# A change to a kernel

A Trainium2 kernel in Tile. Each change is traced through the code before it is run; then its result is given, and at the end why.

## The inputs

From the reference program:

~~~python
D_MODEL = 1024
BATCH = 1
SEQ = 1024
DEPTH = 1
N_MEM = 256
D_MIX = D_MODEL
ML_HEADS = 4
ML_DH = D_MIX // 2 // ML_HEADS
ML_W = ML_HEADS * ML_DH
ML_CHUNK = 64
CONV_W = 4
FX_HEADS = 8
FX_DH = (D_MIX - ML_W) // FX_HEADS
FX_W = FX_HEADS * FX_DH
Q_BLOCK = 128
X_HEADS = 4
X_DH = D_MODEL // X_HEADS
D_FF = 4 * D_MODEL
EPS = 1e-6
IN_SIZES = (2 * ML_W, ML_W, ML_W, ML_HEADS, ML_HEADS, FX_W, FX_W, FX_W, FX_HEADS)
IN_COLS = 4 * ML_W + 2 * ML_HEADS + 3 * FX_W + FX_HEADS
kernel_name = "hymba_mlstm_fox_hybrid"
_drawn_inputs = setup_inputs
def setup_inputs(seed: int = 0) -> dict:
    key = jax.random.key(seed)
    ks = jax.random.split(key, 24)
    f32 = jnp.float32
    def w(k, shape, fan_in):
        return jax.random.normal(k, shape, f32) * (fan_in ** -0.5)
    def gain(k, shape):
        return 1.0 + 0.1 * jax.random.normal(k, shape, f32)
    def small(k, shape):
        return 0.01 * jax.random.normal(k, shape, f32)
    return {
        "x": jax.random.normal(ks[0], (BATCH, SEQ, D_MODEL), f32),
        "mem": jax.random.normal(ks[1], (BATCH, N_MEM, D_MODEL), f32),
        "ln1": gain(ks[2], (DEPTH, D_MODEL)),
        "w_in": w(ks[3], (DEPTH, D_MODEL, IN_COLS), D_MODEL),
        "ml_conv_w": w(ks[4], (DEPTH, CONV_W, 2 * ML_W), CONV_W),
        "ml_conv_b": small(ks[5], (DEPTH, 2 * ML_W)),
        "ml_b_i": small(ks[6], (DEPTH, ML_HEADS)),
        "ml_b_f": 3.0 + 0.1 * jax.random.normal(ks[7], (DEPTH, ML_HEADS), f32),
        "ml_norm": gain(ks[8], (DEPTH, ML_W)),
        "fx_b_f": 3.0 + 0.1 * jax.random.normal(ks[9], (DEPTH, FX_HEADS), f32),
        "w_out": w(ks[10], (DEPTH, D_MIX, D_MODEL), D_MIX),
        "ln_x": gain(ks[11], (DEPTH, D_MODEL)),
        "ln_mem": gain(ks[12], (DEPTH, D_MODEL)),
        "w_xq": w(ks[13], (DEPTH, D_MODEL, D_MODEL), D_MODEL),
        "w_xkv": w(ks[14], (DEPTH, D_MODEL, 2 * D_MODEL), D_MODEL),
        "w_xo": w(ks[15], (DEPTH, D_MODEL, D_MODEL), D_MODEL),
        "ln2": gain(ks[16], (DEPTH, D_MODEL)),
        "w_ff1": w(ks[17], (DEPTH, D_MODEL, D_FF), D_MODEL),
        "w_ff2": w(ks[18], (DEPTH, D_FF, D_MODEL), D_FF),
        "ln_f": gain(ks[19], (D_MODEL,)),
    }
def setup_inputs(seed=0):
    import zlib
    import numpy as np
    out = dict(_drawn_inputs(seed))
    spreads = {}
    factors = {'ml_conv_b': 8.0,
     'ml_b_i': 64.0,
     'ml_b_f': 30.192,
     'fx_b_f': 31.696,
     'ln_x': 5.23,
     'ln_mem': 3.704}
    for name, (base, spread) in spreads.items():
        noise = np.random.default_rng([zlib.crc32(name.encode()), seed]).standard_normal(out[name].shape)
        drawn = base * np.exp(spread * noise) if base else spread * noise
        out[name] = __import__('jax').numpy.asarray(drawn.astype(out[name].dtype))
    for name, factor in factors.items():
        out[name] = (out[name] * factor).astype(out[name].dtype)
    return out
~~~

## The kernel

This version passes the check below.

~~~python
from contextlib import ExitStack
import numpy as np
import concourse.bass as bass
import concourse.tile as tile
from concourse import mybir
from concourse._compat import with_exitstack
F32 = mybir.dt.float32
F32R = mybir.dt.float32r
AF = mybir.ActivationFunctionType
ALU = mybir.AluOpType
PSUM = bass.MemoryType.PSUM
DRAM = bass.MemoryType.DRAM
P = 128
T = 1024
TH = 512
D = 1024
KT = D // P
NM = 256
MLH = 4
FXH = 8
FXD = 64
XH = 4
DFF = 4096
EPS = 1e-6
BIG = 1e30
def log1p_poly(degree=11):
    n = 400
    t = np.cos(np.pi * (np.arange(n) + 0.5) / n)
    x = (t + 1) / 2
    c = np.polynomial.chebyshev.Chebyshev.fit(x, np.log1p(x) / x, degree - 1, domain=[0, 1])
    return [float(v) for v in c.convert(kind=np.polynomial.Polynomial).coef[::-1]]
@with_exitstack
def hybrid_layer(ctx: ExitStack, tc: tile.TileContext, a: dict, out: bass.AP):
    nc = tc.nc
    v, s, g = nc.vector, nc.scalar, nc.gpsimd
    pool = ctx.enter_context(tc.tile_pool(name="sb", bufs=1))
    psum = ctx.enter_context(tc.tile_pool(name="ps", bufs=1, space=PSUM))
    dram = ctx.enter_context(tc.tile_pool(name="dr", bufs=1, space=DRAM))
    count = [0]
    def name(tag):
        count[0] += 1
        return f"{tag}_{count[0]}"
    def sb(tag, shape, bufs, dt=F32):
        return pool.tile(shape, dt, tag=tag, name=name(tag), bufs=bufs)
    def act(dt=F32R):
        return sb("act", [P, 8, TH], 6, dt)
    BUFS = dict(a=1, b=2, c=2, d=2, e=2, f=2, p=2, y=1)
    def w4(shape=(P, 1024), dt=F32):
        t = sb("w4", [P, 1024], 9, dt)[: shape[0]]
        return t.rearrange("p (a b) -> p a b", b=shape[2]) if len(shape) == 3 else t
    def z4():
        return sb("z4", [P, T + 3], 2)
    def w2(tag, n=512, dt=F32, p=P):
        return sb("r_" + tag, [P, 512], BUFS[tag], dt)[:p, :n]
    def col(tag, n=1, bufs=3):
        return sb("c_" + tag, [P, 8], bufs)[:, :n]
    def ps_tile(tag, bufs, width=512):
        return psum.tile([P, width], F32, tag=tag, name=name(tag), bufs=bufs)
    def sc():
        return ps_tile("sc", 2, 1024)
    def tp():
        return ps_tile("tp", 2)
    def ov_():
        return ps_tile("ov", 1)
    turn = [0]
    banks = ["mm", "tp", "tp"]
    def mm():
        turn[0] += 1
        tag = banks[turn[0] % len(banks)]
        return ps_tile(tag, 1 if tag == "mm" else 2)
    def const(n, shape, dt=F32):
        return pool.tile(shape, dt, tag=n, name=n, bufs=1)
    load = nc.sync.dma_start
    ones = const("ones", [P, 1])
    g.memset(ones, 1.0)
    ident = const("ident", [P, P])
    g.memset(ident, 1.0)
    g.affine_select(out=ident, in_=ident, pattern=[[-1, P]], compare_op=ALU.is_equal, fill=0.0, base=0, channel_multiplier=1)
    BF16 = mybir.dt.bfloat16
    identb = const("identb", [P, P], BF16)
    v.tensor_copy(identb, ident)
    causal = const("causal", [P, P], BF16)
    g.memset(causal, 0.0)
    g.affine_select(out=causal, in_=causal, pattern=[[-1, P]], compare_op=ALU.is_ge, fill=-BIG, base=0, channel_multiplier=1)
    half = const("half", [P, 8])
    g.memset(half, -0.5)
    vec = const("vec", [P, a["vec"].shape[1]])
    def split(hi, lo, src, scale=None):
        if scale is None:
            s.activation(hi, src, AF.Copy)
            v.tensor_tensor(out=lo, in0=src, in1=hi.bitcast(F32), op=ALU.subtract)
        else:
            s.activation(hi, src, AF.Copy, scale=scale)
            v.scalar_tensor_tensor(out=lo, in0=src, scalar=scale, in1=hi.bitcast(F32), op0=ALU.mult, op1=ALU.subtract)
    aid = [v]
    spare = {}
    def rotate(*tags):
        spare[tags] = spare.get(tags, -1) + 1
        return w2(tags[spare[tags] % len(tags)])
    def weights(src):
        raw = sb("wr", [P, 1024], 2)
        load(raw, src)
        hi = sb("wh", [P, 1024], 3, F32R)
        lo = sb("wl", [P, 1024], 3, F32R)
        s.activation(hi, raw, AF.Copy)
        aid[0].tensor_tensor(out=lo, in0=raw, in1=hi.bitcast(F32), op=ALU.subtract)
        return hi, lo
    def mm3(ps, w, x, first, last):
        nc.tensor.matmul(ps, w[1], x[0], start=first, stop=False)
        nc.tensor.matmul(ps, w[0], x[1], start=False, stop=False)
        nc.tensor.matmul(ps, w[0], x[0], start=False, stop=last)
    def both(pair, f):
        return f(pair[0]), f(pair[1])
    def rsqrt_cols(out_, sums, scale, n):
        var = col("var", n)
        v.tensor_scalar(out=var, in0=sums, scalar1=scale, scalar2=EPS, op0=ALU.mult, op1=ALU.add)
        y = col("y", n)
        g.tensor_tensor(out=y, in0=var, in1=half[:, :n], op=ALU.pow)
        t = col("t", n)
        v.tensor_tensor(out=t, in0=y, in1=y, op=ALU.mult)
        v.tensor_tensor(out=t, in0=t, in1=var, op=ALU.mult)
        v.tensor_scalar(out=t, in0=t, scalar1=-0.5, scalar2=1.5, op0=ALU.mult, op1=ALU.add)
        v.tensor_tensor(out=out_, in0=y, in1=t, op=ALU.mult)
    def spread(ps, cols, n):
        for t in range(n):
            nc.tensor.matmul(ps[:, t * P : (t + 1) * P], cols[:, t : t + 1].broadcast_to([P, P]), ident, start=True, stop=True)
    def sum_cols(ps, src, n):
        for t in range(n):
            nc.tensor.matmul(ps[:, t : t + 1], src[:, t * P : (t + 1) * P], ones, start=True, stop=True)
    def square_sum(acc, x, first):
        sq = acc if first else w2("c")
        s.activation(sq, x, AF.Square)
        if not first:
            v.tensor_tensor(out=acc, in0=sq, in1=acc, op=ALU.add)
    def rsqrt_row(acc, r, nt, parts=1):
        ps = ov_()
        for t in range(nt):
            for e in range(parts):
                at = (e * nt + t) * P
                nc.tensor.matmul(ps[:, t : t + 1], acc[:, at : at + P], ones, start=e == 0, stop=e == parts - 1)
        rsqrt_cols(r, ps[:, :nt], 1.0 / D, nt)
        rb = ov_()
        spread(rb, r, nt)
        return rb[:, : nt * P]
    def norm_spread(x):
        acc = w2("b")
        for k in range(KT):
            square_sum(acc, x[:, k], k == 0)
        return rsqrt_row(acc, col("r", 4), 4)
    def norm_split(x, gain, hi, lo):
        rb = norm_spread(x)
        for k in range(KT):
            h = w2("f")
            v.scalar_tensor_tensor(out=h, in0=x[:, k], scalar=vec[:, gain + k : gain + k + 1], in1=rb, op0=ALU.mult, op1=ALU.mult)
            split(hi[:, k], lo[:, k], h)
    row = const("row", [P, T])
    rcol = const("rcol", [P, 8])
    def proj(w, x, tiles, kn=KT, order=None, into=None):
        wv = both(w, lambda t: t.rearrange("p (k c) -> p k c", k=kn))
        for half, n in order or [(hf, n) for n in range(tiles) for hf in range(2)]:
            ps = mm() if into is None else into
            for k in range(kn):
                mm3(ps, both(wv, lambda t: t[:, k, n * P : (n + 1) * P]), both(x[half], lambda t: t[:, k]), k == 0, k == kn - 1)
            yield n, half, ps
    VEC = {}
    at = 0
    for n_, w_ in (("ln1", 8), ("ln_x", 8), ("ln_mem", 8), ("ln2", 8), ("ln_f", 8), ("conv_w", 32), ("conv_b", 8), ("ml_norm", 4), ("b_i", 1), ("b_f", 1)):
        VEC[n_] = at
        at += w_
    load(vec, a["vec"])
    kxd = dram.tile([XH, P, 2, 2, NM], F32, name="kxd")
    vxd = dram.tile([XH, P, 2, 2, NM], F32, name="vxd")
    hmd = dram.tile([P, 2, KT, NM], F32, name="hmd")
    row_m = const("row_m", [P, NM])
    rcol_m = const("rcol_m", [P, 2])
    def mem_prepare():
        acc = w2("b")
        for i in range(KT // 2):
            raw = w2("f")
            load(raw.rearrange("p (k c) -> p k c", k=2), a["mem"][:, 2 * i : 2 * i + 2])
            square_sum(acc, raw, i == 0)
            hi = w2("p", dt=F32R)
            for e in range(2):
                c = slice(e * NM, e * NM + NM)
                gain = vec[:, VEC["ln_mem"] + 2 * i + e :][:, 0:1]
                split(hi[:, c], raw[:, c].bitcast(F32R), raw[:, c], gain)
            for p_, t in enumerate((hi.bitcast(F32), raw)):
                load(hmd[:, p_, 2 * i : 2 * i + 2], t.rearrange("p (k c) -> p k c", k=2))
        s.activation(row_m, rsqrt_row(acc, rcol_m, 2, 2), AF.Copy)
    def mem_keys(hm, n):
        w = both(weights(a["w_xk"][n]), lambda t: t.rearrange("p (k c) -> p k c", k=KT))
        ps = mm()
        for k in range(KT):
            mm3(ps[:, :NM], both(w, lambda t: t[:, k]), (hm[:, 0, k], hm[:, 1, k]), k == 0, k == KT - 1)
        lo = w2("p", NM)
        with tc.high_priority():
            v.tensor_tensor(out=lo, in0=ps[:, :NM], in1=row_m, op=ALU.mult)
        hi = w2("p", NM, F32R)
        split(hi, lo.bitcast(F32R), lo)
        load(kxd[n // 2, :, 0, n % 2], hi.bitcast(F32))
        load(kxd[n // 2, :, 1, n % 2], lo)
    def mem_values(hm, hd):
        ws = [both(weights(a["w_xv"][hd, i]), lambda t: t.rearrange("p (k c) -> p k c", k=4)) for i in range(2)]
        for t in range(2):
            ps = mm()[:, :NM]
            for k in range(KT):
                x = (hm[:, 0, k, t * P : (t + 1) * P], hm[:, 1, k, t * P : (t + 1) * P])
                mm3(ps, x, both(ws[k // 4], lambda z: z[:, k % 4]), k == 0, k == KT - 1)
            o = w2("p", dt=F32R).rearrange("p (e c) -> p e c", e=2)
            with tc.high_priority():
                split(o[:, 0], o[:, 1], ps, rcol_m[:, t : t + 1])
            load(vxd[hd, :, :, t], o.bitcast(F32))
    wg_raw = z4()[:, : KT * 16].rearrange("p (k c) -> p k c", k=KT)
    load(wg_raw, a["w_gate"])
    xs = [act(F32), act(F32)]
    h = [(act(), act()), (act(), act())]
    for hf in range(2):
        for k in range(KT):
            load(xs[hf][:, k], a["x"][:, k, hf * TH : hf * TH + TH])
    for hf in range(2):
        acc = w2("b")
        for k in range(KT):
            split(h[hf][0][:, k], h[hf][1][:, k], xs[hf][:, k], vec[:, VEC["ln1"] + k :][:, 0:1])
            square_sum(acc, xs[hf][:, k], k == 0)
        s.activation(row[:, hf * TH : hf * TH + TH], rsqrt_row(acc, rcol[:, 4 * hf : 4 * hf + 4], 4), AF.Copy)
    GW = 12
    wg = w4((P, KT, P), F32R)
    g.memset(wg.bitcast(F32), 0.0)
    for src, dst in ((slice(0, 4), 0), (slice(4, 16), 64)):
        n_ = src.stop - src.start
        split(wg[:, :, dst : dst + n_], wg[:, :, dst + 32 : dst + 32 + n_], wg_raw[:, :, src])
    lf = w4((GW, T))
    ii = w4((GW, T))
    for hf in range(2):
        ps = mm()
        for k in range(KT):
            for p_ in (1, 0):
                nc.tensor.matmul(ps, wg[:, k], h[hf][p_][:, k], start=k == 0 and p_ == 1, stop=k == KT - 1 and p_ == 0)
        sl = slice(hf * TH, hf * TH + TH)
        for dst, q, b in ((ii, 0, "b_i"), (lf, 64, "b_f")):
            t = w2("c", p=GW)
            s.activation(t, ps[q + 32 : q + 32 + GW], AF.Copy)
            v.tensor_tensor(out=t, in0=ps[q : q + GW], in1=t, op=ALU.add)
            v.tensor_tensor(out=t, in0=t, in1=row[:GW, sl], op=ALU.mult)
            v.tensor_scalar(out=dst[:, sl], in0=t, scalar1=vec[0:GW, VEC[b] : VEC[b] + 1], scalar2=None, op0=ALU.add)
    e = w4((GW, T))
    s.activation(e, lf, AF.Abs)
    s.activation(e, e, AF.Exp, scale=-1.0)
    poly = log1p_poly()
    q = w4((GW, T))
    v.tensor_scalar(out=q, in0=e, scalar1=poly[0], scalar2=poly[1], op0=ALU.mult, op1=ALU.add)
    v.tensor_tensor(out=q, in0=q, in1=e, op=ALU.mult)
    for c in poly[2:]:
        v.scalar_tensor_tensor(out=q, in0=q, scalar=c, in1=e, op0=ALU.add, op1=ALU.mult)
    v.scalar_tensor_tensor(out=lf, in0=lf, scalar=0.0, in1=q, op0=ALU.min, op1=ALU.subtract)
    on = w4((GW, T))
    g.memset(on, 1.0)
    cum = e
    v.tensor_tensor_scan(out=cum, data0=on, data1=lf, initial=0.0, op0=ALU.mult, op1=ALU.add)
    rel = q
    v.tensor_tensor(out=rel, in0=ii, in1=cum, op=ALU.subtract)
    run = ii
    v.tensor_tensor_scan(out=run[0:MLH], data0=rel[0:MLH], data1=rel[0:MLH], initial=0.0, op0=ALU.max, op1=ALU.max)
    top = lf
    v.tensor_tensor(out=top[0:MLH], in0=cum[0:MLH], in1=run[0:MLH], op=ALU.add)
    neg = on
    v.tensor_scalar(out=neg[0:MLH], in0=run[0:MLH], scalar1=-1.0, scalar2=None, op0=ALU.mult)
    rows = dram.tile([MLH, T], F32, name="rows")
    load(rows, neg[0:MLH])
    gcol = const("gcol", [P, 8, MLH])
    emc = const("emc", [P, 8, MLH])
    for dst, src in ((gcol, rel), (emc, top)):
        tps = ov_()
        for j in range(8):
            nc.tensor.transpose(tps[:, j * MLH : (j + 1) * MLH], src[0:MLH, j * P : (j + 1) * P], ident[:MLH, :MLH])
        s.activation(dst.rearrange("p a b -> p (a b)"), tps[:, : 8 * MLH], AF.Copy if dst is gcol else AF.Exp, scale=1.0 if dst is gcol else -1.0)
    decay = dram.tile([2, 2, GW, T], F32, name="decay")
    cut = (w4(dt=F32R)[:GW], w4(dt=F32R)[:GW])
    for sign in range(2):
        split(cut[0], cut[1], cum, 1.0 - 2.0 * sign)
        for p_ in range(2):
            load(decay[sign, p_], cut[p_].bitcast(F32))
    def token_major(w_src, sink):
        for c in range(2):
            ws = [both(weights(w_src[c, i]), lambda t: t.rearrange("p (k c) -> p k c", k=4)) for i in range(2)]
            for t in range(8):
                hf, tt = divmod(t, 4)
                ps = mm()[:, 0:256]
                for k in range(KT):
                    x = both(h[hf], lambda z: z[:, k, tt * P : (tt + 1) * P])
                    mm3(ps, x, both(ws[k // 4], lambda z: z[:, k % 4]), k == 0, k == KT - 1)
                sink(t, c, ps)
    def conv_silu(n, hi, lo):
        w = weights(a["w_in"][n])
        z = z4()
        g.memset(z[:, 0:3], 0.0)
        for _, hf, ps in proj(w, h, 1):
            v.tensor_tensor(out=z[:, 3 + hf * TH : 3 + hf * TH + TH], in0=ps, in1=row[:, hf * TH : hf * TH + TH], op=ALU.mult)
        y = z4()[:, :T]
        cw = VEC["conv_w"] + 4 * n
        v.tensor_scalar(out=y, in0=z[:, 0:T], scalar1=vec[:, cw : cw + 1], scalar2=vec[:, VEC["conv_b"] + n : VEC["conv_b"] + n + 1], op0=ALU.mult, op1=ALU.add)
        for j in range(1, 4):
            v.scalar_tensor_tensor(out=y, in0=z[:, j : j + T], scalar=vec[:, cw + j : cw + j + 1], in1=y, op0=ALU.mult, op1=ALU.add)
        t = z[:, 0:T]
        s.activation(t, y, AF.Tanh, scale=0.5)
        v.scalar_tensor_tensor(out=y, in0=t, scalar=1.0, in1=y, op0=ALU.add, op1=ALU.mult)
        split(hi, lo, y, 0.5)
    mix = dram.tile([2, 2, P, KT, TH], F32, name="mix")
    mv = (act(), act())
    def mv_sink(t, c, ps):
        split(mv[0][:, t, c * 256 : c * 256 + 256], mv[1][:, t, c * 256 : c * 256 + 256], ps, rcol[:, t : t + 1])
    def ml_head(hd, q, k, og):
        fac = col("fac", 8)
        nums = []
        dens = col("dens", 8)
        sqs = col("sqs", 8)
        for hf in range(2):
            nmb = w2("a")
            load(nmb, rows[hd : hd + 1, hf * TH : hf * TH + TH].broadcast_to([P, TH]))
            num = ov_()
            acc = w2("b")
            last = 4 * hf + 3
            for j in range(last + 1):
                d0 = max(0, j - 4 * hf)
                c0 = min(d0 * P, 256)
                if j % 2 == 0:
                    spp = sc()
                sp = spp[:, j % 2 * 512 : j % 2 * 512 + 512]
                ks = both(k, lambda z: z[:, j * P : (j + 1) * P])
                mm3(sp[:, c0:], ks, both(q, lambda z: z[:, hf * TH + c0 : hf * TH + TH]), True, True)
                wt = acc if j == 0 else w2("c")
                s.activation(wt[:, c0:], nmb[:, c0:], AF.Exp, bias=gcol[:, j, hd : hd + 1])
                if j >= 4 * hf:
                    n_ = d0 * P + P - c0
                    g.affine_select(out=wt[:, c0 : c0 + n_], in_=wt[:, c0 : c0 + n_], pattern=[[1, n_]], compare_op=ALU.is_ge, fill=0.0, base=c0 - d0 * P, channel_multiplier=-1)
                v.scalar_tensor_tensor(out=wt[:, c0:], in0=sp[:, c0:], scalar=float(P) ** -0.5, in1=wt[:, c0:], op0=ALU.mult, op1=ALU.mult)
                wh, wl = w2("d", dt=F32R), w2("e", dt=F32R)
                split(wh[:, c0:], wl[:, c0:], wt[:, c0:])
                if j:
                    g.tensor_tensor(out=acc[:, c0:], in0=wt[:, c0:], in1=acc[:, c0:], op=ALU.add)
                mm3(num[:, c0:], both(mv, lambda z: z[:, j, hd * P : (hd + 1) * P]), (wh[:, c0:], wl[:, c0:]), j == 0, j == last)
            nsb = w2("f")
            s.activation(nsb, num, AF.Copy)
            sq = w2("c")
            s.activation(sq, num, AF.Square)
            ps = sc()
            sum_cols(ps[:, 0:4], acc, 4)
            sum_cols(ps[:, 4:8], sq, 4)
            s.activation(dens[:, 4 * hf : 4 * hf + 4], ps[:, 0:4], AF.Abs)
            v.tensor_copy(sqs[:, 4 * hf : 4 * hf + 4], ps[:, 4:8])
            nums.append(nsb)
        v.tensor_tensor(out=dens, in0=dens, in1=emc[:, :, hd], op=ALU.max)
        rd = col("rd", 8)
        v.reciprocal(rd, dens)
        v.tensor_tensor(out=sqs, in0=sqs, in1=rd, op=ALU.mult)
        v.tensor_tensor(out=sqs, in0=sqs, in1=rd, op=ALU.mult)
        rsqrt_cols(fac, sqs, 1.0 / P, 8)
        v.tensor_tensor(out=fac, in0=fac, in1=rd, op=ALU.mult)
        for hf in range(2):
            fb = sc()[:, :TH]
            spread(fb, fac[:, 4 * hf : 4 * hf + 4], 4)
            y = nums[hf]
            v.scalar_tensor_tensor(out=y, in0=y, scalar=vec[:, VEC["ml_norm"] + hd : VEC["ml_norm"] + hd + 1], in1=fb, op0=ALU.mult, op1=ALU.mult)
            v.scalar_tensor_tensor(out=y, in0=og[:, hf * TH : hf * TH + TH], scalar=1.0, in1=y, op0=ALU.add, op1=ALU.mult)
            yh, yl = w2("y", dt=F32R), y.bitcast(F32R)
            split(yh, yl, y, 0.5)
            load(mix[hf, 0, :, hd], yh.bitcast(F32))
            load(mix[hf, 1, :, hd], yl.bitcast(F32))
    fqk = dram.tile([2, 2, 4, P, T], F32, name="fqk")
    def fx_project(which, n):
        w = weights(a["w_in"][12 + 4 * which + n])
        for _, hf, ps in proj(w, h, 1):
            lo = w2("p")
            v.scalar_tensor_tensor(out=lo, in0=ps, scalar=1.0 if which else FXD ** -0.5, in1=row[:, hf * TH : hf * TH + TH], op0=ALU.mult, op1=ALU.mult)
            hi = w2("p", dt=F32R)
            split(hi, lo.bitcast(F32R), lo)
            load(fqk[which, 0, n, :, hf * TH : hf * TH + TH], hi.bitcast(F32))
            load(fqk[which, 1, n, :, hf * TH : hf * TH + TH], lo)
    fvd = dram.tile([8, P, 2, 512], F32, name="fvd")
    def fv_sink(t, c, ps):
        o = w2("p", dt=F32R).rearrange("p (h c) -> p h c", h=4)
        split(o[:, :, 0:FXD], o[:, :, FXD:], ps.rearrange("p (h c) -> p h c", h=4), rcol[:, t : t + 1])
        load(fvd[t, :, c], o.rearrange("p h c -> p (h c)").bitcast(F32))
    def ml_project(hd):
        q = (w4(dt=F32R), w4(dt=F32R))
        k = (w4(dt=F32R), w4(dt=F32R))
        conv_silu(hd, *q)
        conv_silu(MLH + hd, *k)
        og = w4()
        for _, hf, ps in proj(weights(a["w_in"][8 + hd]), h, 1):
            o = og[:, hf * TH : hf * TH + TH]
            v.tensor_tensor(out=o, in0=ps, in1=row[:, hf * TH : hf * TH + TH], op=ALU.mult)
            s.activation(o, o, AF.Tanh, scale=0.5)
        return q, k, og
    token_major(a["w_mv"], mv_sink)
    mem_prepare()
    ready = ml_project(0)
    for hd in range(MLH):
        ml_head(hd, *ready)
        if hd < MLH - 1:
            ready = ml_project(hd + 1)
        else:
            token_major(a["w_fv"], fv_sink)
        fx_project(0, hd)
        fx_project(1, hd)
    fv = []
    for t in range(8):
        o = w4(dt=F32R)
        load(o.bitcast(F32), fvd[t].rearrange("p a b -> p (a b)"))
        fv.append(o.rearrange("p (h c) -> p h c", h=FXH))
    stacks = []
    for _ in range(2):
        t = act().rearrange("p a b -> p (a b)").rearrange("p (i c) -> p i c", i=4)
        g.memset(t[0:FXD, 2:4].bitcast(F32), 0.0)
        g.memset(t[32:34, 2].bitcast(F32), 1.0)
        g.memset(t[0:2, 3].bitcast(F32), 1.0)
        stacks.append(t)
    def fx_load(hd):
        n, e = divmod(hd, 2)
        hs = stacks[hd % 2]
        rng = slice(e * FXD, e * FXD + FXD)
        lo_, up = slice(0, FXD), slice(FXD, P)
        for rows_, i, which, part in ((lo_, 0, 0, 0), (up, 0, 0, 1), (lo_, 1, 1, 0), (up, 1, 1, 0), (up, 2, 0, 0), (up, 3, 1, 1)):
            load(hs[rows_, i].bitcast(F32), fqk[which, part, n, rng, :])
        for at_, i, sign in ((0, 2, 0), (32, 3, 1)):
            load(hs[at_ : at_ + 2, i].bitcast(F32), decay[sign, :, MLH + hd, :])
    def fx_scores(hd, hf):
        qs, kh, qs2, kl = (stacks[hd % 2][:, i] for i in range(4))
        pt = act(F32).rearrange("p a b -> p (a b)").rearrange("p (i c) -> p i c", i=4)
        for d in range(4):
            i = 4 * hf + d
            wid = (i + 1) * P
            it = slice(i * P, (i + 1) * P)
            mx, den, rden = col("mx"), col("den"), col("rden")
            sp = sc()
            for c0 in range(0, wid, 512):
                c1 = min(c0 + 512, wid)
                c2 = max(c1, c0 + 256)
                nc.tensor.matmul(sp[:, c0:c2], qs2[:, it], kl[:, c0:c2], start=True, stop=False)
                nc.tensor.matmul(sp[:, c0:c2], qs[:, it], kh[:, c0:c2], start=False, stop=c1 < wid)
            nc.tensor.matmul(sp[:, wid - P : wid], identb, causal, start=False, stop=True)
            v.tensor_reduce(out=mx, in_=sp[:, :wid], axis=mybir.AxisListType.X, op=ALU.max, negate=True)
            s.activation(pt[:, d, :wid], sp[:, :wid], AF.Exp, bias=mx, accum_out=den)
            v.reciprocal(rden, den)
            g.tensor_scalar(out=pt[:, d, :wid], in0=pt[:, d, :wid], scalar1=rden, scalar2=1.0, op0=ALU.mult, op1=ALU.mult)
        return pt
    def fx_values(hd, hf, pt, om):
        rng = slice(hd % 2 * FXD, hd % 2 * FXD + FXD)
        last = 4 * hf + 3
        ov = ov_()
        for j in range(last + 1):
            d0 = max(0, j - 4 * hf)
            c0 = min(d0 * P, 256)
            ps = tp()
            for d in range(d0, 4):
                nc.tensor.transpose(ps[:, d * P : (d + 1) * P], pt[:, d, j * P : (j + 1) * P], ident)
            ph, pl = w2("d", dt=F32R), w2("e", dt=F32R)
            if d0 == 3:
                g.memset(ph[:, 256:384].bitcast(F32), 0.0)
                g.memset(pl[:, 256:384].bitcast(F32), 0.0)
            split(ph[:, d0 * P :], pl[:, d0 * P :], ps[:, d0 * P :])
            vt = fv[j][:, hd]
            nc.tensor.matmul(ov[:, c0:], vt, pl[:, c0:], start=j == 0, stop=False)
            nc.tensor.matmul(ov[:, c0:], vt, ph[:, c0:], start=False, stop=j == last)
        t = w2("c")
        s.activation(t[0:FXD], ov[FXD:], AF.Copy)
        v.tensor_tensor(out=om[hf][rng], in0=ov[0:FXD], in1=t[0:FXD], op=ALU.add)
    x1d = dram.tile([2, P, KT, TH], F32, name="x1d")
    def mix_load(k0, hf):
        t = act().rearrange("p (e k) c -> p e k c", e=2)
        for p_ in range(2):
            load(t[:, p_].bitcast(F32), mix[hf, p_, :, k0 : k0 + 4])
        return t[:, 0], t[:, 1]
    def out_proj(part, src, hf, sink):
        for c in range(4):
            w = both(weights(a["w_out"][part, c]), lambda t: t.rearrange("p (k c) -> p k c", k=4))
            for e in range(2):
                ps = mm()
                for k in range(4):
                    mm3(ps, both(w, lambda t: t[:, k, e * P : (e + 1) * P]), both(src, lambda t: t[:, k]), k == 0, k == 3)
                sink(2 * c + e, hf, ps)
    def half_sink(n, hf, ps):
        t = rotate("p", "a")
        load(t, a["x"][:, n, hf * TH : hf * TH + TH])
        with tc.high_priority():
            v.tensor_tensor(out=t, in0=ps, in1=t, op=ALU.add)
        load(x1d[hf, :, n], t)
    hm = act().rearrange("p a b -> p (a b)").rearrange("p (e k c) -> p e k c", e=2, k=KT)
    load(hm.bitcast(F32), hmd)
    mix_ml = [mix_load(0, 0)]
    banks[:] = ["mm"]
    fx_load(0)
    fx_load(1)
    MIXB = (6, 0)
    groups = [(hd, hf) for hd in range(FXH) for hf in range(2)]
    pts = {groups[0]: fx_scores(*groups[0])}
    for at, (hd, hf) in enumerate(groups):
        if at + 1 < len(groups):
            pts[groups[at + 1]] = fx_scores(*groups[at + 1])
        if hf and hd + 2 < FXH:
            fx_load(hd + 2)
        if (hd, hf) == MIXB:
            mix_ml.append(mix_load(0, 1))
        if hd % 2 == 0 and hf == 0:
            om = [w2("f"), w2("f")]
        fx_values(hd, hf, pts.pop((hd, hf)), om)
        if hd % 2:
            hi, lo = w2("y", dt=F32R), om[hf].bitcast(F32R)
            split(hi, lo, om[hf])
            load(mix[hf, 0, :, MLH + hd // 2], hi.bitcast(F32))
            load(mix[hf, 1, :, MLH + hd // 2], lo.bitcast(F32))
    aid[0] = g
    for n in range(8):
        mem_keys(hm, n)
    for n in range(XH):
        mem_values(hm, n)
    out_proj(0, mix_ml[0], 0, half_sink)
    out_proj(0, mix_ml[1], 1, half_sink)
    aid[0] = v
    banks[:] = ["mm", "tp", "tp"]
    mix_fx = [mix_load(MLH, hf) for hf in range(2)]
    h2 = []
    for hf in range(2):
        hi, lo = act(), act()
        acc = w2("b")
        def full_sink(n, hf, ps):
            t = rotate("p", "d", "e")
            load(t, x1d[hf, :, n])
            v.tensor_tensor(out=t, in0=ps, in1=t, op=ALU.add)
            load(x1d[hf, :, n], t)
            split(hi[:, n], lo[:, n], t, vec[:, VEC["ln_x"] + n :][:, 0:1])
            square_sum(acc, t, n == 0)
        out_proj(1, mix_fx[hf], hf, full_sink)
        s.activation(row[:, hf * TH : hf * TH + TH], rsqrt_row(acc, col("r", 4), 4), AF.Copy)
        h2.append((hi, lo))
    def cross_head(hd, hf, oh, ol):
        kx, vx = w4(dt=F32R), w4(dt=F32R)
        load(kx.bitcast(F32), kxd[hd].rearrange("p e k c -> p (e k c)"))
        load(vx.bitcast(F32), vxd[hd].rearrange("p e m c -> p (e m c)"))
        kx, vx = (t.rearrange("p (e k c) -> p e k c", e=2, k=2) for t in (kx, vx))
        vx_parts = (vx[:, 0], vx[:, 1])
        q = []
        qp = sc()
        for kk in range(2):
            t = w4(dt=F32R).rearrange("p (e c) -> p e c", e=2)
            for _, _, ps in proj(weights(a["w_xq"][2 * hd + kk]), h2, 1, order=[(hf, 0)], into=qp[:, kk * TH : kk * TH + TH]):
                qf = w2("f")
                v.scalar_tensor_tensor(out=qf, in0=ps, scalar=1.0 / 16.0, in1=row[:, hf * TH : hf * TH + TH], op0=ALU.mult, op1=ALU.mult)
                split(t[:, 0], t[:, 1], qf)
            q.append((t[:, 0], t[:, 1]))
        pts = [(w2("d", dt=F32R), w2("e", dt=F32R)) for _ in range(2)]
        pr = z4()[:, :T].rearrange("p (i c) -> p i c", i=4)
        den, rden, mxc = col("den", 4), col("rden", 4), col("mx", 4)
        sp = sc().rearrange("p (i c) -> p i c", i=4)
        for i in range(4):
            for kk in range(2):
                mm3(sp[:, i], both(q[kk], lambda z: z[:, i * P : (i + 1) * P]), (kx[:, 0, kk], kx[:, 1, kk]), kk == 0, kk == 1)
        v.tensor_reduce(out=mxc, in_=sp, axis=mybir.AxisListType.X, op=ALU.max, negate=True)
        for i in range(4):
            s.activation(pr[:, i], sp[:, i], AF.Exp, bias=mxc[:, i : i + 1], accum_out=den[:, i : i + 1])
        v.reciprocal(rden, den)
        for i in range(4):
            g.tensor_scalar(out=pr[:, i], in0=pr[:, i], scalar1=rden[:, i : i + 1], scalar2=1.0, op0=ALU.mult, op1=ALU.mult)
        for m in range(2):
            ps = tp()
            for i in range(4):
                nc.tensor.transpose(ps[:, i * P : (i + 1) * P], pr[:, i, m * P : (m + 1) * P], ident)
            split(*pts[m], ps)
        for kk in range(2):
            n = 2 * hd + kk
            ov = ov_()
            for m in range(2):
                mm3(ov, both(vx_parts, lambda z: z[:, m, kk * P : (kk + 1) * P]), pts[m], m == 0, m == 1)
            split(oh[:, n], ol[:, n], ov)
    os_ = []
    for hf in range(2):
        oh, ol = act(), act()
        for hd in range(XH):
            cross_head(hd, hf, oh, ol)
        os_.append((oh, ol))
    x2, h3 = [], []
    banks[:] = ["mm", "tp", "tp"]
    for hf in range(2):
        y = act(F32)
        for n in range(KT):
            for _, _, ps in proj(weights(a["w_xo"][n]), os_, 1, order=[(hf, 0)]):
                t = rotate("p", "y", "a")
                load(t, x1d[hf, :, n])
                v.tensor_tensor(out=y[:, n], in0=ps, in1=t, op=ALU.add)
        hi, lo = act(), act()
        norm_split(y, VEC["ln2"], hi, lo)
        h3.append((hi, lo))
        x2.append(y)
    NB = 8
    def ff_up(b):
        us = [(w4(dt=F32R), w4(dt=F32R)) for _ in range(4)]
        ws = {}
        order = [(n, hf) for n in range(4) for hf in range(2)]
        if b == 0:
            order = [(n, hf) for hf in range(2) for n in range(3)] + order[6:]
        for n, hf in order:
            if n not in ws:
                ws[n] = weights(a["w_ff1"][4 * b + n])
            for _, _, ps in proj(ws[n], h3, 1, order=[(hf, 0)]):
                sl = slice(hf * TH, hf * TH + TH)
                r = w2("b")
                s.activation(r, ps, AF.Relu)
                v.tensor_tensor(out=r, in0=r, in1=r, op=ALU.mult)
                split(us[n][0][:, sl], us[n][1][:, sl], r)
        return us
    def ff_down(b, us, halves):
        order = [(n, hf) for n in range(KT) for hf in halves]
        at = None
        for n, hf in order:
            if at != n // 2:
                at = n // 2
                w = both(weights(a["w_ff2"][b, at]), lambda t: t.rearrange("p (k c) -> p k c", k=4))
            ps = mm()
            for k in range(4):
                mm3(ps, both(w, lambda t: t[:, k, (n % 2) * P : (n % 2 + 1) * P]), both(us[k], lambda t: t[:, hf * TH : hf * TH + TH]), k == 0, k == 3)
            v.tensor_tensor(out=x2[hf][:, n], in0=ps, in1=x2[hf][:, n], op=ALU.add)
    for b in range(NB - 1):
        ff_down(b, ff_up(b), (0, 1))
    us = ff_up(NB - 1)
    for hf in range(2):
        ff_down(NB - 1, us, (hf,))
        sl = slice(hf * TH, hf * TH + TH)
        s.activation(row[:, sl], norm_spread(x2[hf]), AF.Copy)
    for hf in range(2):
        sl = slice(hf * TH, hf * TH + TH)
        for k in range(KT):
            y = x2[hf][:, k]
            v.scalar_tensor_tensor(out=y, in0=y, scalar=vec[:, VEC["ln_f"] + k : VEC["ln_f"] + k + 1], in1=row[:, sl], op0=ALU.mult, op1=ALU.mult)
            load(out[:, k, sl], y)
def _layout(i):
    f = lambda n: np.asarray(i[n])
    fm = lambda x: np.ascontiguousarray(x.T.reshape(8, 128, -1).transpose(1, 0, 2))
    vc = lambda x: x.reshape(-1, 128).T
    w_in = f("w_in")[0]
    o = np.cumsum([0, 1024, 512, 512, 4, 4, 512, 512, 512, 8])
    part = lambda n: w_in[:, o[n] : o[n + 1]]
    stat = lambda w, c=128: np.ascontiguousarray(w.reshape(w.shape[0] // 128, 128, w.shape[1] // c, c).transpose(2, 1, 0, 3)).reshape(w.shape[1] // c, 128, -1)
    mov = lambda w: np.ascontiguousarray(w.reshape(2, 4, 128, -1, 256).transpose(3, 0, 2, 1, 4)).reshape(-1, 2, 128, 1024)
    pad = lambda x: np.pad(x, (0, 128 - x.size))[:, None]
    vec = np.concatenate(
        [vc(f(n).reshape(-1)) for n in ("ln1", "ln_x", "ln_mem", "ln2", "ln_f")]
        + [f("ml_conv_w")[0].reshape(4, 8, 128).transpose(2, 1, 0).reshape(128, 32)]
        + [vc(f("ml_conv_b")[0]), vc(f("ml_norm")[0]), pad(f("ml_b_i")[0]), pad(np.concatenate([f("ml_b_f")[0], f("fx_b_f")[0]]))],
        axis=1,
    )
    xkv = f("w_xkv")[0]
    return {
        "x": fm(f("x")[0]),
        "mem": fm(f("mem")[0]),
        "vec": np.ascontiguousarray(vec),
        "w_gate": np.ascontiguousarray(np.concatenate([part(3), part(4), part(8)], axis=1).reshape(8, 128, 16).transpose(1, 0, 2)),
        "w_in": np.concatenate([stat(part(n)) for n in (0, 2, 5, 6)]),
        "w_mv": mov(part(1)),
        "w_fv": mov(part(7)),
        "w_out": np.stack([stat(f("w_out")[0][512 * e : 512 * e + 512], 256) for e in range(2)]),
        "w_xq": stat(f("w_xq")[0]),
        "w_xk": stat(np.ascontiguousarray(xkv[:, :1024])),
        "w_xv": mov(xkv[:, 1024:]),
        "w_xo": stat(f("w_xo")[0]),
        "w_ff1": stat(f("w_ff1")[0]),
        "w_ff2": np.stack([stat(f("w_ff2")[0][512 * b : 512 * b + 512], 256) for b in range(8)]),
    }
def kernel(**inputs):
    import concourse.bacc as _bacc
    from concourse.bass_utils import run_bass_kernel_spmd as _run
    arrays = _layout(inputs)
    nc = _bacc.Bacc("TRN2", target_bir_lowering=False, num_devices=1)
    aps = {n: nc.dram_tensor(n, x.shape, mybir.dt.from_np(x.dtype), kind="ExternalInput").ap() for n, x in arrays.items()}
    out = nc.dram_tensor("out", [P, KT, T], F32, kind="ExternalOutput").ap()
    with tile.TileContext(nc, schedule_with_timeline_sim=True) as tc:
        hybrid_layer(tc, aps, out)
    r = _run(nc, [arrays], core_ids=[0])
    y = r.results[0]["out"]
    return np.ascontiguousarray(y.transpose(2, 1, 0)).reshape(1, T, D)
~~~

## The check

Each version is built for the chip and then run in the instruction-level simulator with its race detector on. The run must end, and the outputs must be finite and agree with the reference within bounds. A version can fail by a data race, a semaphore race, a deadlock, NaN or inf, wrong values, a read of memory that it has not written, or a refusal by the build. The simulator fills memory that was never written with NaN and refuses most reads of bytes that still belong to an earlier tile. Tile gives a tile its slot at its first write; tiles of one tag take their slots in the order in which the code first writes them, while other ready work may be reordered; a deadlock over slots is found when the kernel is built.

## Change 1, to the kernel above

~~~diff
--- before.py
+++ after.py
@@ -98,8 +98,12 @@
         spare[tags] = spare.get(tags, -1) + 1
         return w2(tags[spare[tags] % len(tags)])
     def weights(src):
+        return weight_parts(weight_load(src))
+    def weight_load(src):
         raw = sb("wr", [P, 1024], 2)
         load(raw, src)
+        return raw
+    def weight_parts(raw):
         hi = sb("wh", [P, 1024], 3, F32R)
         lo = sb("wl", [P, 1024], 3, F32R)
         s.activation(hi, raw, AF.Copy)
@@ -210,19 +214,42 @@
             with tc.high_priority():
                 split(o[:, 0], o[:, 1], ps, rcol_m[:, t : t + 1])
             load(vxd[hd, :, :, t], o.bitcast(F32))
+    xa = act(F32)
+    xb = [w4((P, 2, TH)) for _ in range(4)]
+    xs = [[xa[:, k] for k in range(KT)], [xb[k // 2][:, k % 2] for k in range(KT)]]
+    h = [(act(), act()), (act(), act())]
+    mv = (act(), act())
+    def mv_sink(t, c, ps):
+        split(mv[0][:, t, c * 256 : c * 256 + 256], mv[1][:, t, c * 256 : c * 256 + 256], ps, rcol[:, t : t + 1])
+    def load_x(hf, i):
+        for k in range(4 * i, 4 * i + 4):
+            load(xs[hf][k], a["x"][:, k, hf * TH : hf * TH + TH])
+    raws = []
+    for i in range(2):
+        raws.append(weight_load(a["w_mv"][0, i]))
+        load_x(0, i)
+    for i in range(2):
+        load_x(1, i)
     wg_raw = z4()[:, : KT * 16].rearrange("p (k c) -> p k c", k=KT)
     load(wg_raw, a["w_gate"])
-    xs = [act(F32), act(F32)]
-    h = [(act(), act()), (act(), act())]
-    for hf in range(2):
-        for k in range(KT):
-            load(xs[hf][:, k], a["x"][:, k, hf * TH : hf * TH + TH])
+    ws = []
     for hf in range(2):
         acc = w2("b")
+        tiles = [mm()[:, 0:256], mm()[:, 0:256], mm()[:, 0:256], sc()[:, 0:256]]
+        for i in range(2):
+            for k in range(4 * i, 4 * i + 4):
+                split(h[hf][0][:, k], h[hf][1][:, k], xs[hf][k], vec[:, VEC["ln1"] + k :][:, 0:1])
+            if hf == 0:
+                ws.append(both(weight_parts(raws[i]), lambda t: t.rearrange("p (k c) -> p k c", k=4)))
+            for t in range(4):
+                for k in range(4 * i, 4 * i + 4):
+                    x = both(h[hf], lambda z: z[:, k, t * P : (t + 1) * P])
+                    mm3(tiles[t], x, both(ws[i], lambda z: z[:, k % 4]), k == 0, k == KT - 1)
         for k in range(KT):
-            split(h[hf][0][:, k], h[hf][1][:, k], xs[hf][:, k], vec[:, VEC["ln1"] + k :][:, 0:1])
-            square_sum(acc, xs[hf][:, k], k == 0)
+            square_sum(acc, xs[hf][k], k == 0)
         s.activation(row[:, hf * TH : hf * TH + TH], rsqrt_row(acc, rcol[:, 4 * hf : 4 * hf + 4], 4), AF.Copy)
+        for t in range(4):
+            mv_sink(4 * hf + t, 0, tiles[t])
     GW = 12
     wg = w4((P, KT, P), F32R)
     g.memset(wg.bitcast(F32), 0.0)
@@ -280,8 +307,8 @@
         split(cut[0], cut[1], cum, 1.0 - 2.0 * sign)
         for p_ in range(2):
             load(decay[sign, p_], cut[p_].bitcast(F32))
-    def token_major(w_src, sink):
-        for c in range(2):
+    def token_major(w_src, sink, cs=(0, 1)):
+        for c in cs:
             ws = [both(weights(w_src[c, i]), lambda t: t.rearrange("p (k c) -> p k c", k=4)) for i in range(2)]
             for t in range(8):
                 hf, tt = divmod(t, 4)
@@ -306,9 +333,6 @@
         v.scalar_tensor_tensor(out=y, in0=t, scalar=1.0, in1=y, op0=ALU.add, op1=ALU.mult)
         split(hi, lo, y, 0.5)
     mix = dram.tile([2, 2, P, KT, TH], F32, name="mix")
-    mv = (act(), act())
-    def mv_sink(t, c, ps):
-        split(mv[0][:, t, c * 256 : c * 256 + 256], mv[1][:, t, c * 256 : c * 256 + 256], ps, rcol[:, t : t + 1])
     def ml_head(hd, q, k, og):
         fac = col("fac", 8)
         nums = []
@@ -392,7 +416,7 @@
             v.tensor_tensor(out=o, in0=ps, in1=row[:, hf * TH : hf * TH + TH], op=ALU.mult)
             s.activation(o, o, AF.Tanh, scale=0.5)
         return q, k, og
-    token_major(a["w_mv"], mv_sink)
+    token_major(a["w_mv"], mv_sink, (1,))
     mem_prepare()
     ready = ml_project(0)
     for hd in range(MLH):
~~~

### Trace

1. The diff, hunk by hunk.
- Hunk 1 splits `weights` into `weight_load` (tag `wr`, 2 slots) and `weight_parts` (tags `wh` and `wl`, 3 slots each).
- Hunk 2 puts half 0 of x in one `act` tile `xa` and half 1 in four `w4` tiles `xb`. It moves `mv` and `mv_sink` up and loads both `w_mv[0, i]` early. It runs the c = 0 value projection inside the norm loop, into four PSUM tiles per half (tags `mm`, `tp`, `sc`).
- Hunk 3 gives `token_major` a `cs` argument.
- Hunk 4 removes the old `mv` and `mv_sink`.
- Hunk 5 calls `token_major` for `w_mv` with c = 1 only.

2. Hunks 1 and 4. `weights` still returns `weight_parts(weight_load(src))`, which issues the same instructions in the same order. `mv_sink` uses `rcol`, defined above it. Both are neutral.

3. Tag `act`: 6 slots against seven tiles (`xa`, four of `h`, two of `mv`). Does `mv[1]` get a slot?
- First writes, in code order: `xa` (1), `h[0][0]` (2), `h[0][1]` (3), `mv[0]` (4) and `mv[1]` (5) in the half 0 sinks, `h[1][0]` (6), `h[1][1]` (7).
- The seventh needs a release. `h` and `mv` live on, so the slot must come from `xa`.
- The readers of `xa` are the `split` calls and `square_sum(acc, xs[hf][k], k == 0)` of half 0. They need `h[0]`, `r_b` and `r_c`, and nothing from half 1.
- `xa` therefore frees before the half 1 split. Six tiles remain live afterwards, four `h` plus two `mv`, as in the later phases of the original. No cycle forms.

4. Tag `w4`, 9 slots. `w4((P, 2, TH))` rearranges 1024 columns with b = 512 into [128, 2, 512]. `xb[k // 2][:, k % 2]` gives k = 0 → xb0[0], k = 3 → xb1[1], k = 7 → xb3[1]. `load_x(1, 0)` and `load_x(1, 1)` write all eight. The gate section then takes `wg`, `lf`, `ii`, `e`, `q`, `on` and two `cut` tiles, eight in all. With four `xb` live, the sixth of these waits for an `xb` release. That release needs only the half 1 split and squares, which step 3 shows can run. The slots suffice.

5. Weights. Both `raws` fill the two `wr` slots. They are read by `weight_parts(raws[i])` at hf = 0, which takes `wh` and `wl` slots 1 and 2 of 3. `ws` is read again at hf = 1. The next user, `token_major(..., (1,))`, takes slot 3 for its first pair and waits for the hf = 1 matmuls for its second. Those matmuls do not depend on `token_major`, so the wait ends.

6. PSUM rotation. `turn` starts at 0 and `banks = ["mm", "tp", "tp"]`, with the increment made before the lookup.
- hf = 0: turns 1, 2, 3 give `tp`, `tp`, `mm`, plus one `sc`.
- hf = 1: turns 4, 5, 6 give `tp`, `tp`, `mm` again, plus the second `sc` slot.
- Each half needs two `tp` slots, one `mm` slot and one `sc` slot, which matches the buffer counts 2, 1 and 2.
- The bank total is unchanged: 4 + 2 + 1 + 1 = 8.
- Half 1 gets the `tp` and `mm` banks only after `mv_sink(t, 0, tiles[t])` of half 0.

7. Does that sink wait on something that waits on those banks? The sink needs `rcol[:, 0:4]`, which `rsqrt_row` writes through `ov_()`. The tag `ov` has one slot and none of the four tiles uses it. `ps` from `ov_()` is read once, by `rsqrt_cols`, and is then released to `rb`. The sink also needs the `mv` slots of step 3. None of this involves half 1, so the chain ends. The gate matmuls use turns 7 and 8 (`tp`, `tp`) and wait for the half 1 sinks, which do not need the gates.

8. Interleaved accumulation groups. The order in the code is tiles 0..3 with k = 0..3, then tiles 0..3 with k = 4..7. Four groups are open at once. Can one start clear the bits of another?
- The Trainium skill, PSUM — Partial Sum Buffer, states that a first matmul clears the written-bits over the whole bank that holds its output, on the quadrants it writes, and in no other bank.
- The four tiles are live together, and each holds its own bank. `sc()[:, 0:256]` is 1 KiB in the first bank of a two-bank tile.
- `first` is `k == 0`, met only at i = 0, and `mm3` passes it only to its first matmul. `last` is `k == 7`, met at i = 1.
- The `rsqrt_row` starts land in the `ov` bank.
Each group therefore sums 24 matmuls undisturbed.

9. Values. The original computed, for token tile t, the sum over k of `h[hf][:, k, tt*P:(tt+1)*P]` against `ws[k // 4][:, k % 4]`.
- The new loop has k in 4i..4i+3, so `ws[i]` equals `ws[k // 4]`.
- k = 2 uses ws[0][:, 2], k = 4 uses ws[1][:, 0], and k = 7 uses ws[1][:, 3].
- Each view is [128, 256], which matches the 256-wide output.
- The lambdas are called at once inside `both`, so `k` and `t` are current.
- At hf = 0, i = 0, `ws[0]` is appended before its use, and `ws[1]` likewise at i = 1.
The sums are the same as before.

10. The sink's index and scale. `mv_sink(4 * hf + t, 0, tiles[t])` writes token tiles 0..3 and then 4..7, columns 0:256, scaled by `rcol[:, 4*hf + t]`. The `rsqrt_row` call one line earlier writes exactly `rcol[:, 4*hf : 4*hf + 4]`. The call with `(1,)` fills columns 256:512 for all eight tiles before `ml_head` reads column ranges hd·128. Every byte of `mv` has a writer, and `w_fv` keeps both values of c through the default argument.

11. Operands and remaining moves.
- In the sink, ScalarE reads PSUM with a pointer scale. VectorE has one PSUM input, `in0=src`, while the scalar and `in1` are in SBUF. The VectorE read depends on `hi`, so the two engines do not touch the bank together.
- `split` reads `xs` without overwriting it, so the squares moved after the matmuls see raw x.
- `vec` is loaded before its first use.
- `wg_raw` now loads later, still before `split(wg...)`.
- The six loads ahead of it write free slots, or rather all eighteen do: two `wr` loads and sixteen x loads. The sync queue cannot block on a slot there.
- No tag and no slot count is added, so SBUF use is unchanged.

12. Weighing. No step found a fault. The riskiest new accesses are the four accumulation groups left open across i = 0 and i = 1, and the seventh `act` tile. The first is closed by `tiles = [mm()..., mm()..., mm()..., sc()...]`, which puts each group in its own bank. The second is closed by the release of `xa` after the half 0 `square_sum` loop. The remaining risk is a slot deadlock in the tightly filled `act` and PSUM tags, for which no cycle was found. The version is expected to pass.

Verdict before the run: it passes the check (chance of passing: 88 in 100).

### Result

The version passed the check.

## Why change 1 passed

A near version deadlocked:

~~~text
DeadlockException: Deadlock detected!
Tile wr_108_947 (needed by I-948, InstDMACopy from kernel.py::104) is waiting for a slot of tag 'wr' of pool 'sb' (bufs=2); all of that tag's slots are held by wr_101_878, wr_69_587.
Tile wh_70_589 (needed by I-591, InstActivation from kernel.py::109) is waiting for a slot of tag 'wh' of pool 'sb' (bufs=3); all of that tag's slots are held by wh_17_129, wh_19_189, wh_67_583.
Tile act_6_91 (needed by I-297, InstTensorScalarPtr from kernel.py::94) is waiting for a slot of tag 'act' of pool 'sb' (bufs=6); all of that tag's slots are held by act_2_87, act_3_88, act_4_89, act_5_90, act_7_92, act_8_93.
[cut]
~~~

From that version to this one:

~~~diff
--- before.py
+++ after.py
@@ -215,5 +215,7 @@
                 split(o[:, 0], o[:, 1], ps, rcol_m[:, t : t + 1])
             load(vxd[hd, :, :, t], o.bitcast(F32))
-    xs = [act(F32), act(F32)]
+    xa = act(F32)
+    xb = [w4((P, 2, TH)) for _ in range(4)]
+    xs = [[xa[:, k] for k in range(KT)], [xb[k // 2][:, k % 2] for k in range(KT)]]
     h = [(act(), act()), (act(), act())]
     mv = (act(), act())
@@ -222,5 +224,5 @@
     def load_x(hf, i):
         for k in range(4 * i, 4 * i + 4):
-            load(xs[hf][:, k], a["x"][:, k, hf * TH : hf * TH + TH])
+            load(xs[hf][k], a["x"][:, k, hf * TH : hf * TH + TH])
     raws = []
     for i in range(2):
@@ -237,5 +239,5 @@
         for i in range(2):
             for k in range(4 * i, 4 * i + 4):
-                split(h[hf][0][:, k], h[hf][1][:, k], xs[hf][:, k], vec[:, VEC["ln1"] + k :][:, 0:1])
+                split(h[hf][0][:, k], h[hf][1][:, k], xs[hf][k], vec[:, VEC["ln1"] + k :][:, 0:1])
             if hf == 0:
                 ws.append(both(weight_parts(raws[i]), lambda t: t.rearrange("p (k c) -> p k c", k=4)))
@@ -245,5 +247,5 @@
                     mm3(tiles[t], x, both(ws[i], lambda z: z[:, k % 4]), k == 0, k == KT - 1)
         for k in range(KT):
-            square_sum(acc, xs[hf][:, k], k == 0)
+            square_sum(acc, xs[hf][k], k == 0)
         s.activation(row[:, hf * TH : hf * TH + TH], rsqrt_row(acc, rcol[:, 4 * hf : 4 * hf + 4], 4), AF.Copy)
         for t in range(4):
~~~

The tightest place is tag `act`, with 6 slots. The deciding rule is Tile's: a tile gets its slot at first write, in code order per tag, and holds it until its last access, read or write, has finished.

Here seven `act` tiles are first written in the order `xa`, both of `h[0]`, both of `mv`, both of `h[1]`. The seventh takes the slot of `xa`, whose readers all belong to half 0. The line `xb = [w4((P, 2, TH)) for _ in range(4)]` keeps half 1 of x out of the tag.

The near version had `xs = [act(F32), act(F32)]`, eight tiles. By creation order, which the counter in `name` puts into each tile's name, act_6_91 is `h[1][1]`, and the holders are `xs[1]` (act_2_87), `h[0]`, `h[1][0]` and `mv`. `xs[1]` is read by the VectorE half of `split(h[hf][0][:, k], h[hf][1][:, k], ...)`, I-297 at line 94, which must write `h[1][1]`. Reader and slot wait on each other. The `wh` and `wr` waits likely follow: wh_17_129 and wh_19_189 are `ws`, held for the half 1 matmuls.

The original kernel has the same `xs` line, but there `mv` is first written after both `xs` tiles are read, so two `xs` and four `h` fill exactly six slots. The deadlock gave no program; the pass is a simulator result, chip not run.

The trace in hindsight. Step 3 decided it: seven `act` tiles on six slots, with the seventh served by `xa`, whose readers need nothing from half 1. It did not say that moving half 1 into `w4` is what avoids the cycle. Step 5's dependence of `ws` on the half 1 matmuls fits the `wh` wait in the message.

Step 11 miscounts: "all eighteen" loads ahead of `wg_raw` are nineteen, since `load(vec, a["vec"])` also precedes it; that one writes a tile with its own slot, so the finding stands.

The result settles step 12's doubt about a slot deadlock in `act` and PSUM, and in the simulator the four open accumulation groups of step 8.

To carry over. When a change moves the first write of a long-lived tile earlier in a tag whose slots are all used, list that tag's first writes in code order. For each tile beyond the slot count, check that at least one of the tiles that hold the tag's slots has no reader or writer left that writes the waiting tile or waits on something that needs it.
